# A change to a kernel

A Trainium2 kernel in raw Bass. Each change is traced through the code before it is run; then its result is given, and at the end why.

## The inputs

From the reference program:

~~~python
D_MODEL = 1024
BATCH = 1
SEQ = 256
DEPTH = 2
GRID_W = 64
CTX_LEN = 256
EPS = 1e-6
A_HEADS = 4
A_HEAD_DIM = 128
A_WIDTH = A_HEADS * A_HEAD_DIM
SHORT_CONV_W = 5
DELTA_CHUNK = 64
B_Q_HEADS = 8
B_KV_HEADS = 2
B_HEAD_DIM = 64
B_GROUP = B_Q_HEADS // B_KV_HEADS
B_WIDTH = B_Q_HEADS * B_HEAD_DIM
B_KV_WIDTH = B_KV_HEADS * B_HEAD_DIM
ROPE_AXIS_PAIRS = B_HEAD_DIM // 4
ROPE_THETA = 10000.0
Q_BLOCK = 128
OFF_Z_A = 3 * A_WIDTH
OFF_BA_A = OFF_Z_A + A_WIDTH
OFF_Q_B = OFF_BA_A + 4 * A_HEADS
OFF_K_B = OFF_Q_B + B_WIDTH
OFF_V_B = OFF_K_B + B_KV_WIDTH
HYB_IN_WIDTH = OFF_V_B + B_KV_WIDTH
MIX_WIDTH = A_WIDTH + B_WIDTH
CONF_WIDTH = D_MODEL
CONF_KERNEL = 31
FFN_HIDDEN = ((8 * D_MODEL + 3 * 256 - 1) // (3 * 256)) * 256
N_EVEN = (DEPTH + 1) // 2
N_ODD = DEPTH // 2
F32 = jnp.float32
DEPTH_2 = 4
N_MIXERS = 3
ALPHA = (2.0 * DEPTH_2) ** 0.25
BETA = (8.0 * DEPTH_2) ** -0.25
LN_EPS = 1e-5
HEAD_NORM_EPS = 1e-6
HGRN_EXPAND = 128
HGRN_DK = HGRN_EXPAND
def setup_inputs(seed=0):
    out = dict(first_inputs(seed))
    for name, value in second_inputs(seed + 1).items():
        if name != "x":
            out[name + "_2"] = value
    return out
def setup_inputs(seed=0):
    import zlib
    import numpy as np
    out = dict(_drawn_inputs(seed))
    spreads = {}
    factors = {'g_ffn_post': 2.836,
     'hyb_out_norm': 3.832,
     'hyb_q_norm': 8.0,
     'hyb_k_norm': 8.0,
     'conf_b_in': 8.0,
     'conf_dw_b': 5.493,
     'conf_ln_g': 3.162,
     'conf_ln_b': 8.0,
     'conf_b_out': 5.935,
     'hgrn_norm_w_2': 8.0,
     'hgrn_lb_logits_2': 6.299,
     'mlstm_norm_w_2': 8.0,
     's5_a_re_2': 64.0,
     's5_a_im_2': 63.272,
     's5_log_dt_2': 64.0,
     's5_b_re_2': 64.0,
     's5_b_im_2': 64.0,
     's5_c_re_2': 64.0,
     's5_c_im_2': 64.0}
    for name, (base, spread) in spreads.items():
        noise = np.random.default_rng([zlib.crc32(name.encode()), seed]).standard_normal(out[name].shape)
        drawn = base * np.exp(spread * noise) if base else spread * noise
        out[name] = __import__('jax').numpy.asarray(drawn.astype(out[name].dtype))
    for name, factor in factors.items():
        out[name] = (out[name] * factor).astype(out[name].dtype)
    return out
~~~

## The kernel

This version passes the check below. Parts that the changes do not touch are left out, as marked.

~~~python
from contextlib import ExitStack
import numpy as np
import concourse.bass as bass
from concourse import mybir
F32 = mybir.dt.float32
F32R = mybir.dt.float32r
U32 = mybir.dt.uint32
ALU = mybir.AluOpType
ACT = mybir.ActivationFunctionType
AXX = mybir.AxisListType.X
P = 128
D = 1024
KC = D // P
T = 256
TT = T // P
FFN = 2816
FC = FFN // P
# ... lines 18 to 25 stand in the diff
MOD_EARLY = 8
STRIP = 32
STRIPS = P // STRIP
A_HEADS = 4
B_PAIRS = 4
DIRS = 2
DH = DIRS * A_HEADS
CONV_A = 5
CONV_C = 31
PAD_C = CONV_C // 2
CONV_M = 4
HEADS = 8
GROUPS = 64
S5_CH = 16
S5_STATE = 64
S5_TILES = GROUPS * S5_STATE // P
EPS = 1e-6
LN_EPS = 1e-5
ALPHA = 8.0 ** 0.25
LEVELS = [1, 2, 4, 8, 16, 32, 64]
TWO_PI = 6.283185307179586
TURN = 6.283185
PI_1 = 6.28125
PI_2 = 0.0019350051879882812
PI_3 = 3.019916050561733e-07
ROUND = 12582912.0
VECTORS = [
    ("c", KC), ("c_ctx", KC), ("b_mod", 2 * COND),
    ("g_mix_pre", 2 * KC), ("g_mix_post", 2 * KC), ("g_ffn_pre", 2 * KC), ("g_ffn_post", 2 * KC),
    ("hyb_conv_w", CONV_A * 12), ("hyb_out_norm", 1), ("hyb_q_norm", 1), ("hyb_k_norm", 1),
    ("hyb_a_log", 1), ("hyb_dt_bias", 1), ("hyb_beta_w", KC * 8), ("hyb_g_w", KC * 8),
    ("conf_b_in", 2 * KC), ("conf_dw_w", CONV_C * KC), ("conf_dw_b", KC),
    ("conf_ln_g", KC), ("conf_ln_b", KC), ("conf_b_out", KC),
    ("hgrn_norm_w", 2), ("lb_logits", 4 * KC),
    ("mlstm_conv_w", CONV_M * KC), ("mlstm_gate_i", 1), ("mlstm_gate_f", 1), ("mlstm_norm_w", KC),
    ("mlstm_i_w", KC * 8), ("mlstm_f_w", KC * 8),
    ("s5_a_re", S5_TILES), ("s5_a_im", S5_TILES), ("s5_log_dt", S5_TILES), ("s5_d", KC),
    ("ln_g", 8 * KC), ("ln_b", 8 * KC),
]
CONSTANTS = [
    ("ident", P), ("mean", P), ("ones", P), ("ones64", P), ("rope_turn", P),
    ("upto", P), ("from_", P), ("lower_pairs", len(LEVELS) * P), ("upper_pairs", len(LEVELS) * P),
    ("cos", T), ("sin", T), ("head_rows", HEADS * P),
    ("time", T), ("strip_sum", 2),
]
def columns_of(table):
    at, out = 0, {}
    for name, n in table:
        out[name] = (at, n)
        at += n
    return out, at
VEC_AT, VEC_N = columns_of(VECTORS)
CONST_AT, CONST_N = columns_of(CONSTANTS)
# ... lines 79 to 101 left out
        self.ap, self.before, self.full, self.free = ap, before, full, free
class Weights:
# ... lines 104 to 116 left out
    def next(self, pe):
# ... lines 118 to 120 left out
        if i in self.split_slabs:
            s = self.split_slabs.index(i)
            pe.wait_ge(self.split_done, s + 1)
            return self.parts[:, s % SPLITS, 0, :], self.parts[:, s % SPLITS, 1, :]
        pe.wait_ge(self.loaded[i % RING], 16 * (i // RING + 1))
        return self.ring[:, i % RING, :],
# ... lines 127 to 130 left out
    def round_through(self, act, last):
        while self.rounded_to < len(self.split_slabs) and self.split_slabs[self.rounded_to] <= last:
            s = self.rounded_to
            i = self.split_slabs[s]
            act.wait_ge(self.loaded[i % RING], 16 * (i // RING + 1))
            if s >= SPLITS:
                act.wait_ge(self.used, self.split_slabs[s - SPLITS] + 1)
            for half in range(2):
                cols = slice(half * SLAB // 2, (half + 1) * SLAB // 2)
                act.activation(self.parts[:, s % SPLITS, 0, cols], self.ring[:, i % RING, cols], ACT.Identity)\
                   .then_inc(self.rounded, 1)
            self.rounded_to += 1
    def split_through(self, dve, last):
        while self.split_to < len(self.split_slabs) and self.split_slabs[self.split_to] <= last:
            s = self.split_to
            i = self.split_slabs[s]
            for half in range(2):
                cols = slice(half * SLAB // 2, (half + 1) * SLAB // 2)
                dve.wait_ge(self.rounded, 2 * s + half + 1)
                ins = dve.tensor_tensor(self.parts[:, s % SPLITS, 1, cols], self.ring[:, i % RING, cols],
                                        self.parts[:, s % SPLITS, 0, cols].bitcast(F32), ALU.subtract)
            ins.then_inc(self.split_done, 1)
            self.split_to += 1
# ... lines 154 to 164 left out
class Core:
    def __init__(self, nc, ctx, vec_dram, const_dram):
# ... lines 167 to 171 left out
        self.ring = sb("weight_ring", [P, RING, SLAB])
        weight_parts = sb("weight_parts", [P, SPLITS, 2, SLAB], F32R)
# ... lines 174 to 182 left out
        with nc.sbuf_tensor("work", [P, self.work_n], F32) as work:
# ... lines 184 to 191 left out
        self.loaded = [sem(f"slab_loaded{i}") for i in range(RING)]
# ... lines 193 to 203 left out
        self.weights = Weights(self.ring, weight_parts, self.loaded, self.used, sem("slab_rounded"),
                               sem("slab_split"))
# ... lines 206 to 359 left out
class BackgroundModulation:
# ... lines 361 to 377 left out
    def fill(self, pe, pieces, last=None):
        k = self.k
        last = len(self.work) if last is None else last
        while pieces and self.at < 2 * last:
# ... lines 382 to 396 left out
    def take(self, act, pieces, last=None):
        end = min(self.act_at + pieces, 2 * (len(self.work) if last is None else last))
# ... lines 399 to 409 left out
        later_gains(k, dve, 0)
        gain(k, dve, 1, 0, 1, "g_mix_pre", 0, 1.0)
        later_gains(k, dve, 1).then_inc(self.ready[0], 1)
        dve.wait_ge(*self.ready)
def root_inverse(act, chain, out, sums, eps, free=None):
    ins = act.activation(out, sums, ACT.Ln, bias=eps)
    if free is None:
        chain.link(ins)
    else:
        ins.then_inc(free[0], 1)
        act.wait_ge(*free)
    return act.activation(out, out, ACT.Exp, scale=-0.5)
def round_normed(act, hi, x, gain, shift, hi_ready):
    for c in range(KC):
        act.activation(hi[:, c, :], x[:, c, :], ACT.Identity, scale=gain[:, c:c + 1], bias=shift[:, c:c + 1])\
           .then_inc(hi_ready[c][0], 1)
def split_normed(k, dve, out, parts, x, gain, shift, hi_ready, ready, out_ready=None):
    out_ready = out_ready or k.counter("normed_whole").events(KC)
    for c in range(KC):
        dve.tensor_scalar(out[:, c, :], x[:, c, :], gain[:, c:c + 1], shift[:, c:c + 1], ALU.mult, ALU.add)\
           .then_inc(out_ready[c][0], 1)
    for c in range(KC):
        dve.wait_ge(*out_ready[c])
        dve.wait_ge(*hi_ready[c])
        dve.tensor_tensor(parts[1][:, c, :], out[:, c, :], parts[0][:, c, :].bitcast(F32), ALU.subtract)\
           .then_inc(ready[c][0], 1)
    dve.wait_ge(*ready[-1])
class PreNorm(Stage):
    def __init__(self, core, x, x_ready, out, gain, shift, split=False, sq_at=AT_SQ):
        self.x, self.x_ready, self.out, self.gain, self.shift = x, x_ready, out, gain, shift
        self.split, self.sq_at = split, sq_at
        super().__init__(core)
    def setup(self):
        k = self.k
        self.sq = k.area(self.sq_at, KC, T)
        self.rs = k.area(AT_RS, T)
        self.squared = k.counter("squared").events(KC)
        self.job = k.job()
        self.root = k.counter("root_ready").event()
        self.next_slab = k.weights.count
        if self.split:
            self.hi_ready = k.counter("input_rounded").events(KC)
            self.scaled = k.counter("norm_scaled").event()
            self.parts = k.x_parts[:, 0], k.x_parts[:, 1]
        self.ready = k.counter("normed_ready").events(KC)
        self.root_free, k.root_free = k.root_free, self.ready[-1]
    def scalar(self, act):
        for c in range(KC):
            act.wait_ge(*self.x_ready[c])
            act.activation(self.sq[:, c, :], self.x[:, c, :], ACT.Square).then_inc(self.squared[c][0], 1)
        act.wait_ge(*self.job.full)
        if self.root_free:
            act.wait_ge(*self.root_free)
        root_inverse(act, self.k.act, self.rs, self.job.ap[:, 0:T], self.k.eps[:, 0:1], self.job.free)\
            .then_inc(self.root[0], 1)
        self.k.weights.round_through(act, self.next_slab)
        if self.split:
            act.wait_ge(*self.scaled)
            round_normed(act, self.parts[0], self.out, self.gain, self.shift, self.hi_ready)
    def tensor(self, pe):
        begin(pe, self.job)
        for c in range(KC):
            pe.wait_ge(*self.squared[c])
            mm = pe.matmul(self.job.ap[:, 0:T], self.k.c("mean"), self.sq[:, c, :],
                           start=(c == 0), stop=(c == KC - 1))
        mm.then_inc(self.job.full[0], 1)
    def vector(self, dve):
        k = self.k
        dve.wait_ge(*self.root)
        if self.split:
            dve.tensor_tensor(self.out, self.x, over_chunks(self.rs, KC), ALU.mult).then_inc(self.scaled[0], 1)
            dve.wait_ge(*self.scaled)
            split_normed(k, dve, k.area(AT_PARTS, KC, T), self.parts, self.out, self.gain, self.shift, self.hi_ready,
                         self.ready)
            k.weights.split_through(dve, self.next_slab)
            return
        k.dve.link(dve.tensor_tensor(self.out, self.x, over_chunks(self.rs, KC), ALU.mult))
        for c in range(KC):
            dve.tensor_scalar(self.out[:, c, :], self.out[:, c, :], self.gain[:, c:c + 1],
                              self.shift[:, c:c + 1], ALU.mult, ALU.add).then_inc(self.ready[c][0], 1)
        dve.wait_ge(*self.ready[-1])
class OutProjection(Stage):
    def __init__(self, core, x, x_ready, chunks, rms_gain=None, bias=None, ln=None, glu=False, split=False):
        self.x, self.x_ready, self.chunks = x if isinstance(x, tuple) else (x,), x_ready, chunks
        self.split = split
        self.rms_gain, self.bias, self.ln, self.glu = rms_gain, bias, ln, glu
        super().__init__(core)
    def setup(self):
        k = self.k
        self.y = k.area(AT_Y, KC, T)
        self.sq = k.area(AT_SQ, KC, T)
        self.rs = k.area(AT_RS, T)
        self.gate = k.area(AT_RS, 2, T)
        self.y_ready = k.counter("y_ready_act" if self.ln is None else "y_ready").events(KC)
        self.y_squared = k.counter("y_squared").events(KC)
        if self.glu:
            self.gate_used = k.counter("out_gate_used").events(KC)
            self.out_jobs = [k.job(free) for free in self.gate_used]
        else:
            self.out_jobs = [k.job(free) for free in (self.y_squared if self.ln is None else self.y_ready)[1::2]]
        self.sum_job = k.job()
        if self.ln is not None:
            self.var_job = k.job()
            self.centred = k.counter("centred").event()
        if self.glu:
            self.gated = k.counter("out_gate").events(KC)
        self.root = k.counter("root_ready").event()
        slabs = (2 if self.glu else 1) * self.chunks * KC // SLAB_TILES
        self.slab0 = k.weights.reserve(slabs, len(self.x) == 2)
        self.next_slab = k.weights.count
        self.last_slab = [self.slab0 + (j + 1) * slabs // len(self.out_jobs) - 1 +
                          (1 if (j + 1) * slabs % len(self.out_jobs) else 0) for j in range(len(self.out_jobs))]
        self.h_new = k.counter("residual_ready").events(KC)
        if self.split:
            if self.ln is not None:
                self.scaled = k.counter("norm_scaled").event()
            self.hi_ready = k.counter("input_rounded").events(KC)
            self.parts = k.x_parts[:, 0], k.x_parts[:, 1]
            self.parts_ready = k.counter("normed_ready").events(KC)
            k.parts_ready = self.parts_ready
        k.h_ready = self.h_new
        self.root_free, k.root_free = k.root_free, self.h_new[-1]
    def columns(self, pe, job, n, tiles):
        k = self.k
        out = job.ap[:, tiles * T:(tiles + 1) * T]
        for c in range(self.chunks):
            if self.chunks == KC:
                if n % 2 == 0 and c == 0:
                    self.slab = [s.rearrange("p (k c) -> p k c", k=KC) for s in k.weights.next(pe)]
                w = [s[:, c, (n % 2) * P:(n % 2 + 1) * P] for s in self.slab]
            else:
                i = n * self.chunks + c
                if i % SLAB_TILES == 0:
                    self.slab = [s.rearrange("p (t c) -> p t c", c=P) for s in k.weights.next(pe)]
                w = [s[:, i % SLAB_TILES, :] for s in self.slab]
            if n == 0:
                pe.wait_ge(*self.x_ready[c])
            mm = k.weights.product(pe, out, w, [x[:, c, :] for x in self.x], c == 0, c == self.chunks - 1)
        return mm
    def tensor(self, pe):
        for j, job in enumerate(self.out_jobs):
            begin(pe, job)
            self.columns(pe, job, 2 * j, 0)
            self.columns(pe, job, 2 * j + 1, 1).then_inc(job.full[0], 1)
        begin(pe, self.sum_job)
        rms = self.ln is None
        for c in range(KC):
            pe.wait_ge(*(self.y_squared if rms else self.y_ready)[c])
            mm = pe.matmul(self.sum_job.ap[:, 0:T], self.k.c("mean"), (self.sq if rms else self.y)[:, c, :],
                           start=(c == 0), stop=(c == KC - 1))
        mm.then_inc(self.sum_job.full[0], 1)
        if not rms:
            begin(pe, self.var_job)
            for c in range(KC):
                pe.wait_ge(*self.y_squared[c])
                mm = pe.matmul(self.var_job.ap[:, 0:T], self.k.c("mean"), self.sq[:, c, :],
                               start=(c == 0), stop=(c == KC - 1))
            mm.then_inc(self.var_job.full[0], 1)
    def scalar(self, act):
# ... lines 569 to 575 stand in the diff
                    b = self.bias[:, c:c + 1] if self.bias is not None else 0.0
                    ins = act.activation(self.y[:, c, :], job.ap[:, t * T:(t + 1) * T], ACT.Identity, bias=b)
                    ins.then_inc(self.y_ready[c][0], 1)
                    ins = act.activation(self.sq[:, c, :], job.ap[:, t * T:(t + 1) * T], ACT.Square, bias=b)
                    ins.then_inc(self.y_squared[c][0], 1)
            act.wait_ge(*self.sum_job.full)
            if self.root_free:
                act.wait_ge(*self.root_free)
            root_inverse(act, k.act, self.rs, self.sum_job.ap[:, 0:T], k.eps[:, 0:1], self.sum_job.free)\
                .then_inc(self.root[0], 1)
            if self.split:
                for c in range(KC):
                    act.wait_ge(*self.h_new[c])
                    act.activation(self.parts[0][:, c, :], k.h[:, c, :], ACT.Identity)\
                       .then_inc(self.hi_ready[c][0], 1)
# ... lines 591 to 597 stand in the diff
                act.activation(self.gate[:, c % 2, :], job.ap[:, T:2 * T], ACT.Sigmoid)\
                   .then_inc(self.gated[c][0], 1)
        k.weights.round_through(act, self.next_slab)
        act.wait_ge(*self.centred)
        for c in range(KC):
            act.activation(self.sq[:, c, :], self.y[:, c, :], ACT.Square).then_inc(self.y_squared[c][0], 1)
        act.wait_ge(*self.var_job.full)
        root_inverse(act, k.act, self.rs, self.var_job.ap[:, 0:T], k.eps[:, 1:2], self.var_job.free)\
            .then_inc(self.root[0], 1)
        if self.split:
            act.wait_ge(*self.scaled)
            gain, shift = (k.v(n, self.ln * KC, KC) for n in ("ln_g", "ln_b"))
            round_normed(act, self.parts[0], self.y, gain, shift, self.hi_ready)
    def vector(self, dve):
# ... lines 612 to 618 stand in the diff
                dve.scalar_tensor_tensor(k.h[:, c, :], self.y[:, c, :], self.rms_gain[:, c:c + 1], k.h[:, c, :],
                                         ALU.mult, ALU.add).then_inc(self.h_new[c][0], 1)
            dve.wait_ge(*self.h_new[-1])
            if self.split:
                for c in range(KC):
                    dve.wait_ge(*self.hi_ready[c])
                    dve.tensor_tensor(self.parts[1][:, c, :], k.h[:, c, :], self.parts[0][:, c, :].bitcast(F32),
                                      ALU.subtract).then_inc(self.parts_ready[c][0], 1)
                dve.wait_ge(*self.parts_ready[-1])
# ... lines 628 to 634 stand in the diff
                dve.wait_ge(*self.gate_used[c])
                dve.scalar_tensor_tensor(self.y[:, c, :], k.h[:, c, :], ALPHA, self.y[:, c, :], ALU.mult, ALU.add)\
# ... lines 637 to 643 stand in the diff
                    dve.scalar_tensor_tensor(self.y[:, c, :], k.h[:, c, :], ALPHA, job.ap[:, t * T:(t + 1) * T],
                                             ALU.mult, ALU.add).then_inc(self.y_ready[c][0], 1)
        dve.wait_ge(*self.sum_job.full)
        dve.tensor_copy(self.rs, self.sum_job.ap[:, 0:T]).then_inc(self.sum_job.free[0], 1)
        dve.wait_ge(*self.sum_job.free)
        dve.tensor_tensor(self.y, self.y, over_chunks(self.rs, KC), ALU.subtract).then_inc(self.centred[0], 1)
        dve.wait_ge(*self.root)
        gain, shift = (k.v(n, self.ln * KC, KC) for n in ("ln_g", "ln_b"))
        if self.split:
            dve.tensor_tensor(self.y, self.y, over_chunks(self.rs, KC), ALU.mult).then_inc(self.scaled[0], 1)
            dve.wait_ge(*self.scaled)
            split_normed(k, dve, k.h, self.parts, self.y, gain, shift, self.hi_ready, self.parts_ready, self.h_new)
            return
        k.dve.link(dve.tensor_tensor(self.y, self.y, over_chunks(self.rs, KC), ALU.mult))
        for c in range(KC):
            dve.tensor_scalar(k.h[:, c, :], self.y[:, c, :], gain[:, c:c + 1], shift[:, c:c + 1],
                              ALU.mult, ALU.add).then_inc(self.h_new[c][0], 1)
        dve.wait_ge(*self.h_new[-1])
class GateUp(Stage):
    def __init__(self, core, x, x_ready):
        self.x, self.x_ready = x, x_ready
        super().__init__(core)
    def setup(self):
        k = self.k
        self.hid = k.area(AT_HID_NEW, 2, T)
        self.parts = k.hid_parts[:, 0], k.hid_parts[:, 1]
        self.slab0 = k.weights.reserve(FC, True)
        self.silu = k.counter("gate_ready").events(FC)
        self.whole = k.counter("hidden_whole").events(FC)
        self.rounded = k.counter("hidden_rounded").events(FC)
        self.ready = k.counter("hidden_ready").events(FC)
        self.jobs = [k.job(free) for free in self.whole]
    def tensor(self, pe):
        k = self.k
        for j, job in enumerate(self.jobs):
            begin(pe, job)
            slab = [s.rearrange("p (k c) -> p k c", k=KC) for s in k.weights.next(pe)]
            for half in range(2):
                for c in range(KC):
                    if j == 0:
                        pe.wait_ge(*self.x_ready[c])
                    mm = k.weights.product(pe, job.ap[:, half * T:(half + 1) * T],
                                           [s[:, c, half * P:(half + 1) * P] for s in slab],
                                           [x[:, c, :] for x in self.x], c == 0, c == KC - 1)
# ... lines 688 to 701 stand in the diff
            dve.wait_ge(*self.whole[j])
            dve.tensor_copy(hi, hid).then_inc(self.rounded[j][0], 1)
            dve.wait_ge(*self.rounded[j])
            dve.tensor_tensor(lo, hid, hi.bitcast(F32), ALU.subtract).then_inc(self.ready[j][0], 1)
def feed_forward(k, x, x_ready, **residual):
    up = GateUp(k, x, x_ready)
    return [up, OutProjection(k, up.parts, up.ready, FC, **residual)]
MIXERS = {}
SPLIT_MIXERS = ("hgrn0", "hgrn1", "mlstm")
T2 = 2 * T
N4 = A_HEADS * P
H_A = 0
H_Q = 6656
H_K = H_Q + A_HEADS * T
H_V = H_K + A_HEADS * T2
H_Z = H_V + A_HEADS * T2
H_QB = H_Z + A_HEADS * T
H_KB = H_QB + B_PAIRS * T
H_VB = H_KB + T2
H_PAD = H_VB + T2
H_GATE = H_PAD + 3 * 2 * (T + CONV_A - 1)
H_MIX = H_GATE + 3 * T2
H_END = H_MIX + KC * T
H_P = 0
H_PT = H_P + 2 * T2
H_VT = H_PT + 2 * 4 * T
H_GB = 0
H_L = H_GB + 16 * P
H_X = H_L + 16 * P
H_XT = H_QB
H_QS = H_XT + 16 * P
H_KT = H_END
H_VTOK = H_KT + 8 * P
H_S = H_VTOK + 8 * P
H_LM = H_S + 2 * DH * P
SEQS = 2
class HybridProjection(Stage):
    def setup(self):
        k = self.k
        self.a = k.area(H_A, KC, T2)
        self.norms = [PreNorm(k, k.area(H_END, KC, T), [(k.consts_loaded, 64)] * KC, self.a[:, :, 0:T],
                              k.coef[:, 1, :], k.mod[:, 0:KC, 1], sq_at=AT_Y),
                      PreNorm(k, k.h[:, :, :], k.h_ready, self.a[:, :, T:T2],
                              k.coef[:, 0, :], k.mod[:, 0:KC, 0], sq_at=AT_Y)]
        self.gate_jobs = k.take(2)
        self.beta = k.area(H_GATE, T2)[0:8, :]
        self.g = k.area(H_GATE + T2, T2)[0:8, :]
        self.g_abs = k.area(H_GATE + 2 * T2, T2)[0:8, :]
        lat = slice(T, T2)
        q, kk, v = k.area(H_Q, A_HEADS, T), k.area(H_K, A_HEADS, T2), k.area(H_V, A_HEADS, T2)
        z, qb = k.area(H_Z, A_HEADS, T), k.area(H_QB, B_PAIRS, T)
        every = slice(0, T2)
# ... lines 754 to 1058 left out
class Delta(Stage):
# ... lines 1060 to 1062 left out
    def setup(self):
# ... lines 1064 to 1114 left out
        for i, (step, _, _) in enumerate(self.steps):
            zero = s == 0 and step == 0
            last = s == 1 and step == 1
            self.ws_jobs.append(None if zero else k.job(self.v_new[i]))
            self.kv_jobs.append(None if last else k.job(self.s_new[i]))
# ... lines 1120 to 1265 left out
    def vector(self, dve):
# ... lines 1267 to 1323 left out
        for g, (d, t) in enumerate(self.groups):
            last = (P - 1) * (1 - d)
            at = (s * TT + t) * 8 + d * 4
            dve.tensor_tensor(k.cols[:, C_TAIL, g * 4:g * 4 + 4], self.gb[:, g, :, last],
                              k.cols[:, C_GC, at:at + 4], ALU.subtract)
            ins = dve.tensor_copy(k.cols[:, C_LAST, g * 4:g * 4 + 4], self.gb[:, g, :, last])
# ... lines 1330 to 1611 left out
                if j == 0:
                    pe.wait_ge(*x_ready[c])
                mm = k.weights.product(pe, job.ap[:, half * T:(half + 1) * T],
                                       [s[:, c, half * P:(half + 1) * P] for s in slab],
                                       [part[:, c, :] for part in x], c == 0, c == KC - 1)
        mm.then_inc(job.full[0], 1)
def project_tokens(k, pe, x, jobs):
    for job in jobs:
        begin(pe, job)
        slab = [s.rearrange("p (k c) -> p k c", k=KC) for s in k.weights.next(pe)]
        for t in range(TT):
            for c in range(KC):
                mm = k.weights.product(pe, job.ap[:, t * 256:(t + 1) * 256],
                                       [part[:, c, t * P:(t + 1) * P] for part in x],
                                       [s[:, c, :] for s in slab], c == 0, c == KC - 1)
        mm.then_inc(job.full[0], 1)
def pair(job):
    return job.ap[:, :].rearrange("p (a t) -> p a t", a=2)
class HgrnIn(Stage):
    def __init__(self, core, layer):
        self.layer = layer
        super().__init__(core)
    def setup(self):
        k = self.k
        self.x_ready = k.parts_ready
        self.slab0 = k.weights.reserve(16, True)
        self.q, self.kk, self.b = (k.area(at, KC, T) for at in (M_Q, M_K, M_B))
        self.v, self.g = k.area(M_V, TT, D), k.area(M_G, KC, T)
        self.raw, self.soft = k.area(M_E, KC, T), k.area(M_E + KC * T, KC, T)
        self.q_ready = k.counter("mixer_q").events(4)
        self.f_taken = k.counter("forget_taken").events(4)
        self.v_ready = k.counter("mixer_v").events(4)
        self.g_ready = k.counter("mixer_g").events(4)
        self.jobs = [k.job(e) for e in self.q_ready + self.f_taken + self.v_ready + self.g_ready]
        if self.layer:
            self.bound_shift = k.counter("bound_shift").event()
            self.bound_log = k.counter("bound_log").event()
            self.bound_sums = k.counter("bound_sums").event()
            self.bound_exp = k.counter("bound_exp").event()
            self.bound = k.counter("bound_ready").event()
            self.dist = k.counter("log_distance").event()
            self.log_sum = k.counter("log_sum").event()
        self.k_exp = k.counter("k_sigmoid").event()
        self.log1p = k.counter("log1p_ready").event()
        self.ready = k.counter("decay_cumulated").event()
        self.small = k.cols[:, :, :].rearrange("p a b -> p (a b)")
    def tensor(self, pe):
        k = self.k
        x = k.x_parts[:, 0], k.x_parts[:, 1]
        project_columns(k, pe, x, self.x_ready, self.jobs[0:8])
        project_tokens(k, pe, x, self.jobs[8:12])
        project_columns(k, pe, x, self.x_ready, self.jobs[12:16])
# ... lines 1664 to 1670 stand in the diff
            act.wait_ge(*self.bound_sums)
            act.activation(self.small[:, 56:72], self.small[:, 56:72], ACT.Ln).then_inc(self.bound_log[0], 1)
        for j in range(4):
            round_to(j + 1)
            act.wait_ge(*self.jobs[j].full)
            act.activation(self.q[:, 2 * j:2 * j + 2, :], pair(self.jobs[j]), ACT.Silu).then_inc(self.q_ready[j][0], 1)
        for j in range(4):
            round_to(4 + j + 1)
            act.wait_ge(*self.jobs[4 + j].full)
            act.activation(self.raw[:, 2 * j:2 * j + 2, :], pair(self.jobs[4 + j]), ACT.Identity)\
               .then_inc(self.f_taken[j][0], 1)
            act.wait_ge(*self.f_taken[j])
        k.act.link(act.activation(self.kk, self.raw, ACT.Sigmoid, scale=-1.0))
        round_to(9)
        k.act.link(act.activation(self.soft, self.raw, ACT.Abs))
        k.act.link(act.activation(self.soft, self.soft, ACT.Exp, scale=-1.0))
        round_to(10)
        act.activation(self.soft, self.soft, ACT.Ln, bias=k.eps[:, 2:3]).then_inc(self.log1p[0], 1)
        round_to(11)
        if self.layer:
            act.wait_ge(*self.dist)
            k.act.link(act.activation(self.soft, self.soft, ACT.Abs))
            k.act.link(act.activation(self.soft, self.soft, ACT.Exp, scale=-1.0))
            round_to(12)
            act.activation(self.soft, self.soft, ACT.Ln, bias=k.eps[:, 2:3]).then_inc(self.log_sum[0], 1)
        for j in range(4):
            round_to(8 + j + 1)
            act.wait_ge(*self.jobs[8 + j].full)
            act.activation(self.v[:, :, j * 256:(j + 1) * 256], pair(self.jobs[8 + j]), ACT.Identity)\
               .then_inc(self.v_ready[j][0], 1)
        for j in range(4):
            round_to(12 + j + 1)
            act.wait_ge(*self.jobs[12 + j].full)
            act.activation(self.g[:, 2 * j:2 * j + 2, :], pair(self.jobs[12 + j]), ACT.Silu)\
               .then_inc(self.g_ready[j][0], 1)
    def vector(self, dve):
        k, chain = self.k, self.k.dve
        s = self.small
        logits = [k.v("lb_logits", i * KC, KC) for i in range(4)]
        if self.layer:
            most, rest = s[:, 72:80], s[:, 80:88]
            chain.link(dve.tensor_tensor(rest, logits[1], logits[2], ALU.max))
            chain.link(dve.tensor_tensor(rest, rest, logits[3], ALU.max))
            chain.link(dve.tensor_tensor(most, rest, logits[0], ALU.max))
            for i in range(4):
                ins = dve.tensor_tensor(s[:, i * 8:i * 8 + 8], logits[i], most, ALU.subtract)
            for i in range(1, 4):
                ins = dve.tensor_tensor(s[:, 24 + i * 8:32 + i * 8], logits[i], rest, ALU.subtract)
            ins.then_inc(self.bound_shift[0], 1)
            dve.wait_ge(*self.bound_exp)
            chain.link(dve.tensor_tensor(s[:, 56:64], s[:, 0:8], s[:, 8:16], ALU.add))
            chain.link(dve.tensor_tensor(s[:, 56:64], s[:, 56:64], s[:, 16:24], ALU.add))
# ... lines 1723 to 1733 left out
        def split_to(n):
            k.weights.split_through(dve, self.slab0 + n)
# ... lines 1736 to 1929 left out
class MlstmIn(Stage):
    def setup(self):
        k = self.k
        self.x_ready = k.parts_ready
        self.slab0 = k.weights.reserve(12, True)
        self.qk, self.v, self.o = k.area(M_Q, KC, T), k.area(M_V, TT, D), k.area(M_G, KC, T)
        self.pad = k.area(L_PAD, KC, T + CONV_M - 1)
        self.rows = k.area(L_ROWS, 8, T)
        self.gate_taken = k.counter("mlstm_gate_taken").events(2)
        self.gate_jobs = [k.job(e) for e in self.gate_taken]
        self.qk_taken = k.counter("mixer_q").events(4)
        self.v_ready = k.counter("mixer_v").events(4)
        self.o_ready = k.counter("mixer_g").events(4)
        self.jobs = [k.job(e) for e in self.qk_taken + self.v_ready + self.o_ready]
        self.edge = k.counter("pad_clear").event()
        self.convolved = k.counter("convolved").events(KC)
        self.qk_ready = k.counter("mlstm_qk").events(KC)
        self.log1p = k.counter("log1p_ready").event()
        self.rows_ready = k.counter("mlstm_rows").event()
        self.a_taken = k.counter("mlstm_a_columns").event()
        self.a_job = k.job(self.a_taken)
    def tensor(self, pe):
        k = self.k
        for job, name in zip(self.gate_jobs, ("mlstm_i_w", "mlstm_f_w")):
            begin(pe, job)
            w = k.v(name, 0, KC * 8).rearrange("p (k c) -> p k c", k=KC)
            for c in range(KC):
                pe.wait_ge(*self.x_ready[c])
                mm = pe.matmul(job.ap[0:8, 0:T], w[:, c, :], k.h[:, c, :], start=(c == 0), stop=(c == KC - 1))
            mm.then_inc(job.full[0], 1)
        x = k.x_parts[:, 0], k.x_parts[:, 1]
        project_columns(k, pe, x, self.x_ready, self.jobs[0:4])
        project_tokens(k, pe, x, self.jobs[4:8])
        project_columns(k, pe, x, self.x_ready, self.jobs[8:12])
        begin(pe, self.a_job)
        pe.wait_ge(*self.rows_ready)
        for t in range(TT):
            mm = pe.transpose(self.a_job.ap[:, t * 8:t * 8 + 8], self.rows[0:8, 1, t * P:(t + 1) * P],
                              k.c("ident", 0, 8, rows=8))
        mm.then_inc(self.a_job.full[0], 1)
    def scalar(self, act):
        k = self.k
        r = self.rows
        act.wait_ge(*self.edge)
        act.wait_ge(*self.gate_jobs[0].full)
        act.activation(r[0:8, 0, :], self.gate_jobs[0].ap[0:8, 0:T], ACT.Identity, bias=k.v("mlstm_gate_i", rows=8))\
           .then_inc(self.gate_taken[0][0], 1)
        act.wait_ge(*self.gate_jobs[1].full)
        act.activation(r[0:8, 2, :], self.gate_jobs[1].ap[0:8, 0:T], ACT.Identity, bias=k.v("mlstm_gate_f", rows=8))\
           .then_inc(self.gate_taken[1][0], 1)
        act.wait_ge(*self.gate_taken[1])
        k.act.link(act.activation(r[0:8, 3, :], r[0:8, 2, :], ACT.Abs))
# ... lines 1982 to 1993 stand in the diff
        for c in range(KC):
# ... lines 1995 to 2001 stand in the diff
    def vector(self, dve):
        k, chain, r = self.k, self.k.dve, self.rows
        for e in self.x_ready:
            dve.wait_ge(*e)
        dve.memset(self.pad[:, :, 0:3], 0.0).then_inc(self.edge[0], 1)
        dve.wait_ge(*self.log1p)
        chain.link(dve.tensor_scalar(r[0:8, 2, :], r[0:8, 2, :], 0.0, None, ALU.min))
        chain.link(dve.tensor_tensor(r[0:8, 2, :], r[0:8, 2, :], r[0:8, 3, :], ALU.subtract))
        chain.link(dve.tensor_tensor_scan(r[0:8, 4, :], k.eps[0:8, 2:3].broadcast_to([8, T]), r[0:8, 2, :], 0.0, ALU.mult, ALU.add))
        chain.link(dve.tensor_tensor(r[0:8, 1, :], r[0:8, 0, :], r[0:8, 4, :], ALU.subtract))
        chain.link(dve.tensor_tensor_scan(r[0:8, 5, :], r[0:8, 1, :], r[0:8, 1, :], 0.0, ALU.max, ALU.max))
# ... lines 2013 to 2019 stand in the diff
                src, out = self.pad[:, c, j:j + T], self.qk[:, c, :]
                if j == 0:
                    ins = dve.tensor_scalar(out, src, w, None, ALU.mult)
                else:
                    ins = dve.scalar_tensor_tensor(out, src, w, out, ALU.mult, ALU.add)
                if j < CONV_M - 1:
                    chain.link(ins)
            ins.then_inc(self.convolved[c][0], 1)
        k.weights.split_through(dve, self.slab0 + 12)
        dve.wait_ge(*self.a_job.full)
        dve.tensor_copy(k.cols[:, 0, 0:16], self.a_job.ap[:, 0:16]).then_inc(self.a_taken[0], 1)
        dve.wait_ge(*self.a_taken)
class MlstmAttention(Stage):
    def __init__(self, core, src):
        self.src = src
        super().__init__(core)
    def setup(self):
        k = self.k
        n = HEADS
        self.att = k.area(M_ATT, HEADS, 3, P)
        self.dt = k.area(L_DT, 2, 3 * P)
        self.den, self.en = k.area(L_DEN, 2, T), k.area(L_EN, 2, T)
        self.sq = k.area(L_SQ, KC, T)
        self.out = k.area(M_OUT, KC, T)
        self.diff = k.counter("pair_exponents").events(n)
        self.en_ready = k.counter("mlstm_floor").events(n)
        self.exp = k.counter("pair_exp").events(n)
        self.s_ready = k.counter("mlstm_scores").events(n)
        self.den_ready = k.counter("mlstm_den").events(n)
        self.h_ready = k.counter("mlstm_h").events(n)
        self.row_jobs, self.score_jobs, self.nd_jobs = [], [], []
        for h in range(n + 1):
            if h < n:
                self.row_jobs.append(k.job(self.exp[h]))
                self.score_jobs.append(k.job(self.s_ready[h]))
            if h >= 1:
                self.nd_jobs.append(k.job(self.h_ready[h - 1]))
        self.sq_ready = k.counter("mixer_out_squared").events(4)
        self.sum_jobs = k.take(4)
        self.root = k.counter("mixer_root").events(4)
        self.ready = k.counter("mixer_ready").events(4)
    def tensor(self, pe):
        k, src = self.k, self.src
        pe.wait_ge(*src.a_taken)
        pe.wait_ge(*src.qk_ready[-1])
        pe.wait_ge(*src.v_ready[-1])
        for h in range(HEADS + 1):
            if h < HEADS:
                job = self.row_jobs[h]
                begin(pe, job)
                for i in range(2):
                    mm = pe.matmul(job.ap[:, i * T:(i + 1) * T], k.c("head_rows", h * P, P, rows=8),
# ... lines 2072 to 2185 left out
class S5In(Stage):
    def setup(self):
        k = self.k
        self.x_ready = k.h_ready
        self.slab0 = k.weights.reserve(4, False)
# ... lines 2191 to 2261 left out
def reduce_angle(dve, link, x, n, last):
# ... lines 2263 to 2266 left out
    dve.tensor_scalar(x, x, 3.1415925, -3.1415925, ALU.min, ALU.max).then_inc(last[0], 1)
    dve.wait_ge(*last)
# ... lines 2269 to 2449 left out
def program(nc, stream, vec, const, x, ctx_x, s5_bc, out, which):
    n_slabs = stream.shape[0]
    with ExitStack() as ctx:
# ... lines 2453 to 2461 left out
        def _(sp):
# ... lines 2463 to 2466 left out
            for n in range(n_slabs):
                if n >= RING:
                    sp.wait_ge(*k.weights.free(n - RING))
                sp.dma_start(k.ring[:, n % RING, :], stream[n]).then_inc(k.loaded[n % RING], 16)
# ... lines 2471 to 2628 left out
~~~

## The check

Each version is built for the chip and then run in the instruction-level simulator with its race detector on. The run must end, and the outputs must be finite and agree with the reference within bounds. A version can fail by a data race, a semaphore race, a deadlock, NaN or inf, wrong values, a read of memory that it has not written, or a refusal by the build. The simulator fills memory that was never written with NaN and refuses most reads of bytes that still belong to an earlier tile. The race detector takes semaphore waits and drains, with what follows from them, as order. Queue order serves between TensorE's matmuls and transposes, except in the row-tile case below; on another engine it does not order a compute instruction's write after an earlier compute instruction's read, whatever the distance. It also counts as data races, when nothing orders them, two engines on one PSUM bank and 32-partition quadrant, reads included; two matmuls from different row tiles of one tiling mode into one bank and quadrant; and two Pool instructions in which different Q7 cores both read or both write the same 16 partitions, the cores being counted from each operand's start partition. A wait on an engine's compute instruction covers its earlier compute instructions. Most reads of SBUF or PSUM bytes last written under another tensor's name are refused, padding included.

## Change 1, to the kernel above

~~~diff
--- before.py
+++ after.py
@@ -18,8 +18,9 @@
 COND = 6 * D // P
 SLAB = 2048
 SLAB_TILES = SLAB // P
-RING = 5
-SPLITS = 2
+RING = 3
+SPLITS = 3
+AHEAD = SPLITS - 1
 BANK = 512
 BANKS = 7
 MOD_FIRST = 8
@@ -569,7 +570,7 @@
         k = self.k
         if self.ln is None:
             for j, job in enumerate(self.out_jobs):
-                k.weights.round_through(act, self.last_slab[j] + 1)
+                k.weights.round_through(act, self.last_slab[j] + AHEAD)
                 act.wait_ge(*job.full)
                 for t in range(2):
                     c = 2 * j + t
@@ -591,7 +592,7 @@
             return
         if self.glu:
             for c, job in enumerate(self.out_jobs):
-                k.weights.round_through(act, self.last_slab[c] + 1)
+                k.weights.round_through(act, self.last_slab[c] + AHEAD)
                 act.wait_ge(*job.full)
                 if c >= 2:
                     act.wait_ge(*self.gate_used[c - 2])
@@ -612,7 +613,7 @@
         k = self.k
         if self.ln is None:
             for last in self.last_slab:
-                k.weights.split_through(dve, last + 1)
+                k.weights.split_through(dve, last + AHEAD)
             dve.wait_ge(*self.root)
             k.dve.link(dve.tensor_tensor(self.y, self.y, over_chunks(self.rs, KC), ALU.mult))
             for c in range(KC):
@@ -628,7 +629,7 @@
             return
         if self.glu:
             for c, job in enumerate(self.out_jobs):
-                k.weights.split_through(dve, self.last_slab[c] + 1)
+                k.weights.split_through(dve, self.last_slab[c] + AHEAD)
                 dve.wait_ge(*self.gated[c])
                 dve.tensor_tensor(self.y[:, c, :], job.ap[:, 0:T], self.gate[:, c % 2, :], ALU.mult)\
                    .then_inc(self.gate_used[c][0], 1)
@@ -637,7 +638,7 @@
                    .then_inc(self.y_ready[c][0], 1)
         else:
             for j, job in enumerate(self.out_jobs):
-                k.weights.split_through(dve, self.last_slab[j] + 1)
+                k.weights.split_through(dve, self.last_slab[j] + AHEAD)
                 dve.wait_ge(*job.full)
                 for t in range(2):
                     c = 2 * j + t
@@ -688,14 +689,14 @@
             mm.then_inc(job.full[0], 1)
     def scalar(self, act):
         for j, job in enumerate(self.jobs):
-            self.k.weights.round_through(act, self.slab0 + j + 1)
+            self.k.weights.round_through(act, self.slab0 + j + AHEAD)
             act.wait_ge(*job.full)
             if j >= 2:
                 act.wait_ge(*self.ready[j - 2])
             act.activation(self.hid[:, j % 2, :], job.ap[:, 0:T], ACT.Silu).then_inc(self.silu[j][0], 1)
     def vector(self, dve):
         for j, job in enumerate(self.jobs):
-            self.k.weights.split_through(dve, self.slab0 + j + 1)
+            self.k.weights.split_through(dve, self.slab0 + j + AHEAD)
             dve.wait_ge(*self.silu[j])
             hid, (hi, lo) = self.hid[:, j % 2, :], (part[:, j, :] for part in self.parts)
             dve.tensor_tensor(hid, hid, job.ap[:, T:2 * T], ALU.mult).then_inc(self.whole[j][0], 1)
@@ -1664,7 +1665,7 @@
     def scalar(self, act):
         k = self.k
         def round_to(n):
-            k.weights.round_through(act, self.slab0 + n)
+            k.weights.round_through(act, self.slab0 + n + AHEAD - 1)
         if self.layer:
             act.wait_ge(*self.bound_shift)
             act.activation(self.small[:, 0:56], self.small[:, 0:56], ACT.Exp).then_inc(self.bound_exp[0], 1)
@@ -1982,12 +1983,12 @@
         k.act.link(act.activation(r[0:8, 3, :], r[0:8, 3, :], ACT.Exp, scale=-1.0))
         act.activation(r[0:8, 3, :], r[0:8, 3, :], ACT.Ln, bias=k.eps[0:8, 2:3]).then_inc(self.log1p[0], 1)
         for j in range(4):
-            k.weights.round_through(act, self.slab0 + j + 1)
+            k.weights.round_through(act, self.slab0 + j + AHEAD)
             act.wait_ge(*self.jobs[j].full)
             act.activation(self.pad[:, 2 * j:2 * j + 2, 3:3 + T], pair(self.jobs[j]), ACT.Identity)\
                .then_inc(self.qk_taken[j][0], 1)
         for j in range(4):
-            k.weights.round_through(act, self.slab0 + 4 + j + 1)
+            k.weights.round_through(act, self.slab0 + 4 + j + AHEAD)
             act.wait_ge(*self.jobs[4 + j].full)
             act.activation(self.v[:, :, j * 256:(j + 1) * 256], pair(self.jobs[4 + j]), ACT.Identity)\
                .then_inc(self.v_ready[j][0], 1)
@@ -1995,7 +1996,7 @@
             act.wait_ge(*self.convolved[c])
             act.activation(self.qk[:, c, :], self.qk[:, c, :], ACT.Silu).then_inc(self.qk_ready[c][0], 1)
         for j in range(4):
-            k.weights.round_through(act, self.slab0 + 8 + j + 1)
+            k.weights.round_through(act, self.slab0 + 8 + j + AHEAD)
             act.wait_ge(*self.jobs[8 + j].full)
             act.activation(self.o[:, 2 * j:2 * j + 2, :], pair(self.jobs[8 + j]), ACT.Sigmoid)\
                .then_inc(self.o_ready[j][0], 1)
@@ -2013,7 +2014,7 @@
         dve.scalar_tensor_tensor(r[0:8, 6, :], r[0:8, 4, :], -1.0, r[0:8, 5, :], ALU.mult, ALU.subtract)\
            .then_inc(self.rows_ready[0], 1)
         for c in range(KC):
-            k.weights.split_through(dve, self.slab0 + c // 2 + 1)
+            k.weights.split_through(dve, self.slab0 + c // 2 + AHEAD)
             dve.wait_ge(*self.qk_taken[c // 2])
             for j in range(CONV_M):
                 w = k.v("mlstm_conv_w", j * KC + c)
~~~

### Trace

1. The hunks in order.
- Constants: `RING` 5→3, `SPLITS` 2→3, new `AHEAD = SPLITS - 1` = 2. This resizes `weight_ring`, `weight_parts` and the list `loaded`, and changes every index `% RING` or `% SPLITS`.
- OutProjection.scalar, rms loop: rounds through `last_slab[j] + 2` (was +1).
- OutProjection.scalar, glu loop: the same.
- OutProjection.vector, rms loop: splits through `last + 2`.
- OutProjection.vector, glu loop: splits through `last_slab[c] + 2`.
- OutProjection.vector, plain layer-norm loop: splits through `last_slab[j] + 2`.
- GateUp: both engines, `slab0 + j + 2`.
- HgrnIn.scalar: `round_to(n)` reaches `slab0 + n + 1`.
- MlstmIn.scalar: three loops, +2.
- MlstmIn.vector: convolution loop, +2.

2. Space. A slab is 2048 × 4 = 8192 bytes per partition. Before: the ring holds 5 slabs and the parts 2 × 2, so 9 slabs, 73728 bytes. After: 3 + 3 × 2 = 9 slabs, 73728 bytes. The total is unchanged, so no space fault arises here.

3. Do the counters keep their meaning? The load posts `k.loaded[n % RING], 16`; the readers wait for `16 * (i // RING + 1)`. For slab 7 the slot is 7 % 3 = 1 and the wait is 48, after slabs 1, 4, 7. Slab 7 is not issued before `k.weights.free(n - RING)`, that is free(4), so one load per slot is in flight. The body of `free` is left out. All uses go through the constant, so the printed indices stay consistent.

4. Are the part slots reused safely? Rounding s writes `s % 3` after `self.used >= split_slabs[s - 3] + 1`, which is the PE having finished that slab. Splitting s waits for `rounded >= 2*s + half + 1`, so it follows the rounding. `parts[:, s % SPLITS, 1]` is written after that same chain. The wait closes this.

5. GateUp, by hand with slabs relative to slab0. At j = 0 ACT rounds through 2, then waits for job 0. At j = 1 it rounds 3: load 3 needs slab 0's slot released, which DVE's split of 0 supplies, and `used` past slab 0, which the first matmul of PE job 1 supplies. At j = 10 it rounds 12, needing slab 9 used, which the first matmul of PE job 10 supplies. At j = 21 it rounds 23, the second slab of the OutProjection, needing slab 20 used, which the first matmul of PE job 21 supplies. DVE asks for the same limit as ACT at each j, and ACT issues those roundings before waiting on anything of that j from DVE. No cycle forms here.

6. OutProjection rms and glu. ACT and DVE both go to `last_slab + 2` in the loops, so what DVE waits for is rounded by ACT before its own job wait. With 11 slabs over 4 jobs, `last_slab` is 2, 5, 8, 10. At j = 0 slab 4 needs slab 1 used; slab 1 holds tiles 16 to 31, and job 0 covers tiles 0 to 43, so PE gets there unaided. At j = 3 slab 12 needs slab 9 used, tiles 144 to 159, within job 3 (tiles 132 to 175). These two paths are matched on both engines.

7. OutProjection with `ln` set and no glu. The question is whether ACT rounds as far as DVE now splits. DVE's loop is:
`k.weights.split_through(dve, self.last_slab[j] + AHEAD)` followed by `dve.wait_ge(*job.full)`.
ACT takes neither the rms nor the glu loop. It runs
`k.weights.round_through(act, self.next_slab)` and then `act.wait_ge(*self.centred)`.
`next_slab` is `k.weights.count` just after the stage's own reserve, so it equals slab0 + slabs. That line is not in the diff.

8. Numbers for the feed-forward down projection, slabs = 11: `next_slab` = slab0 + 11. ACT rounds through 11. DVE at j = 0, 1, 2 asks for 4, 7, 10, all within ACT's reach. At j = 3 it asks for 10 + 2 = 12. Before the change it asked for 11, exactly `next_slab`. For a mixer's output projection with KC chunks, slabs = 8 × 8 / 16 = 4 and `last_slab[3]` = slab0 + 3; DVE asks for slab0 + 5 while ACT stops at `next_slab` = slab0 + 4.

9. Is slab `next_slab + 1` a split slab, so that the loop really waits for it? `split_through` only takes entries of `split_slabs`. After a mixer's output projection comes a feed-forward, whose GateUp does `reserve(FC, True)`: 22 split slabs, so `next_slab` and `next_slab + 1` both qualify. After a down projection into HgrnIn it is `reserve(16, True)`, into MlstmIn `reserve(12, True)`. Rounding through `next_slab` already relies on the following stage having reserved before the engine code is emitted. The list of stages is left out, but the code has an `ln` branch with its own split path, and `ln_g` holds 8 × KC columns for such norms, so these stages are present.

10. Could ACT have rounded that slab earlier? GateUp's last call reaches its own slab 23, which is slab 1 of the down projection, not 12. HgrnIn's `round_to(16)` reaches slab0 + 17, and MlstmIn's last call reaches slab0 + 13; each is slab 1 of its successor if the output projection's slabs come next, against a need of slab 5. Nothing printed rounds it in time.

11. The cycle. DVE at j = 3 sits at `dve.wait_ge(self.rounded, 2 * s + half + 1)` for s of slab `next_slab + 1`. The increment comes only from ACT's rounding of that slab, which is issued in a later call. ACT sits at `act.wait_ge(*self.centred)`, and `centred` is incremented by DVE's subtract after the job loop. DVE cannot pass its wait, and ACT cannot pass its own. PE finishes job 3 and then waits for `y_ready`, also from DVE. The three engines stay there on every schedule.

12. Remaining places. HgrnIn: ACT now rounds one further than DVE's `split_to(n)` names, which is the harmless direction, though DVE's calls are left out. MlstmIn: at c = 7 DVE splits slab 3 + 2 = 5, and ACT rounded 5 at j = 3 before waiting for job 3. In ACT's second loop j = 3 rounds 9, whose load needs slab 6 released; DVE splits 6 after the convolutions with `split_through(dve, self.slab0 + 12)`, needing nothing later from ACT than 12, and ACT reaches 13. These close.

13. Weighing. Slot reuse and space hold. The plain layer-norm output projection has DVE demanding one slab more than ACT supplies before the two meet at `centred`. That is certain on every schedule once such a stage is followed by a split stage. Both sides move in every other changed loop; only this one lost its match. The forecast is a deadlock.

Verdict before the run: it deadlocks (chance of passing: 4 in 100).

### Result

The version deadlocked.

~~~text
DeadlockException: Deadlock detected!
simulate(): machine quiescent with 49 timeline(s) still parked — deadlock:
  core 0 I-19488: parked on SemWait { wait: SyncWait { sync_type: semaphore, id: 195, ant_name: Some("centred"), wait_mode: sem_ge_imm, wait_value: Some(2), wait_reg: None }, receive_overhead_ns: 8 }
  core 0 I-23655: parked on SemWait { wait: SyncWait { sync_type: semaphore, id: 122, ant_name: Some("slab_rounded"), wait_mode: sem_ge_imm, wait_value: Some(167), wait_reg: None }, receive_overhead_ns: 7 }
[cut]
~~~

## Trying a fix

Steps 7 to 11 found it. One printed wait is ACT's on `centred` (2); the other is DVE's on `slab_rounded`: 167 = 2 * 83 + 0 + 1, the first half of split slab 83, likely slab `next_slab + 1` of the first layer-norm mixer projection.

~~~diff
--- before.py
+++ after.py
@@ -599,5 +599,5 @@
                 act.activation(self.gate[:, c % 2, :], job.ap[:, T:2 * T], ACT.Sigmoid)\
                    .then_inc(self.gated[c][0], 1)
-        k.weights.round_through(act, self.next_slab)
+        k.weights.round_through(act, self.next_slab + AHEAD - 1)
         act.wait_ge(*self.centred)
         for c in range(KC):
~~~

ACT now rounds through `next_slab + 1` before `centred`, the furthest slab DVE splits in that loop. For 11 slabs, slab 12 needs slab 9 used, and DVE has split through 10 by j = 2; for 4 slabs, slab 5 needs slab 2. PE reaches both unaided. In the glu case the call adds nothing. Space is unchanged. The remaining risk is a left-out stage that does not suit the three-slot ring; it weighs little. Chance of passing: 87 in 100.

The patched version passed the check.

ACT and DVE no longer block each other at the wait on `centred`. The patched version was not run on a chip. It cures the fault; ACT only rounds one slab further before that wait, and the raised depth stays whole. In the forecast "PE reaches both unaided" is too strong: in a split stage PE waits on `split_done`, which DVE posts. The stage named for slab 83 is a guess at the left-out stage list. `PreNorm` keeps `next_slab` on both engines, so it matches.

## Why change 1 failed

The rule comes from the code's waits: an engine may not demand, before its own signal, work that its partner issues only after waiting for that signal. Before the change DVE's limit, `last_slab[3] + 1`, was exactly `next_slab`, as far as ACT rounded. The Trainium skill's architecture page says that engines have their own streams and synchronize only through semaphores; a chip would hang too (not run).

The trace in hindsight. Steps 7, 8 and 11 decided it, and their numbers recount. The message points to the four-slab case as the one likely met first, and the patched version passed with ACT's limit alone moved.

Step 13 is false in "Both sides move in every other changed loop": HgrnIn's `split_to` stays at `self.slab0 + n` while ACT's `round_to` moves, as step 12 itself said, and MlstmIn's second and third scalar loops also move on ACT alone. Step 6 is too strong in "PE gets there unaided": where the projection's slabs are split, PE needs DVE's `split_done` for slab 2 as well, which DVE posts on its way to slab 4.

Step 9 inferred the stage list, which is left out; the result settles that such a stage exists. Steps 3, 5 and 12 rest on the left-out body of `free`.

To carry over. When a prefetch depth is raised, compare, for each signal that the producing engine waits for from the consuming engine, the furthest slab that the consumer asks for before it posts that signal with the furthest that the producer supplies before it waits for it, including calls that the diff leaves alone.
